# A change to a kernel

A Trainium2 kernel in raw Bass. Each change is traced through the code before it is run; then its result is given, and at the end why.

## The inputs

From the reference program:

~~~python
D_MODEL = 1024
BATCH = 1
SEQ = 512
DEPTH = 1
HEAD_DIM = 64
N_BRANCHES = 4
BRANCH_WIDTH = D_MODEL // 4
A_HEADS = BRANCH_WIDTH // HEAD_DIM
A_PATTERNS = ((128, 1), (512, 4), (2048, 16))
A_BLOCK = 128
B_HEADS = BRANCH_WIDTH // HEAD_DIM
B_LATENT = D_MODEL // 16
IDX_HEADS = 8
IDX_DIM = 32
TOPK_MAX = 256
TOPK_DIV = 4
Q_BLOCK = 128
C_HEADS = 4
C_KEY_DIM = 32
C_VAL_DIM = BRANCH_WIDTH // C_HEADS
C_GATE_RANK = 16
C_GATE_TAU = 16.0
C_CHUNK = 64
D_HEADS = 4
D_HEAD_SIZE = BRANCH_WIDTH // D_HEADS
D_DECAY_RANK = 16
D_ICLR_RANK = 16
D_GATE_RANK = 32
D_GN_EPS = 64e-5
D_IN_WIDTH = 3 * BRANCH_WIDTH + D_DECAY_RANK + D_ICLR_RANK + D_GATE_RANK
RPB_BUCKETS = 32
RPB_MAX_DIST = 2048
RPB_HEADS = A_HEADS + B_HEADS
MOE_GROUPS = 4
MOE_PER_GROUP = 8
MOE_EXPERTS = MOE_GROUPS * MOE_PER_GROUP
MOE_TOPK = 2
MOE_HIDDEN = 256
DN_ALPHA = (2 * DEPTH) ** 0.25
DN_BETA = (8 * DEPTH) ** -0.25
LN_EPS = 1e-5
IN_WIDTH = sum(w for _, w in IN_SPLITS)
DEPTH_2 = 2
GRID_W = 64
def setup_inputs(seed=0):
    out = dict(first_inputs(seed))
    for name, value in second_inputs(seed + 1).items():
        if name != "x":
            out[name + "_2"] = value
    return out
def setup_inputs(seed=0):
    import zlib
    import numpy as np
    out = dict(_drawn_inputs(seed))
    spreads = {}
    factors = {'b_kv_gain': 3.473,
     'c_norm_gain': 3.212,
     'd_w2': 3.517,
     'd_a0': 3.596,
     'd_k_k': 8.0,
     'd_k_a': 3.297,
     'd_gn_w': 4.162,
     'd_gn_b': 8.0,
     'router_g_bias': 6.278,
     'router_e_bias': 6.493,
     'norm_mem_g_2': 8.0,
     'ret_norm_g_2': 6.73,
     'pool_scale_2': 4.256,
     'na_q_norm_g_2': 8.0,
     'na_k_norm_g_2': 8.0,
     'na_rpb_2': 56.615,
     'mem_q_norm_g_2': 8.0,
     'mem_k_norm_g_2': 8.0,
     'norm_ffn_g_2': 2.965}
    for name, (base, spread) in spreads.items():
        noise = np.random.default_rng([zlib.crc32(name.encode()), seed]).standard_normal(out[name].shape)
        drawn = base * np.exp(spread * noise) if base else spread * noise
        out[name] = __import__('jax').numpy.asarray(drawn.astype(out[name].dtype))
    for name, factor in factors.items():
        out[name] = (out[name] * factor).astype(out[name].dtype)
    return out
~~~

## The kernel

This version passes the check below. Parts that the changes do not touch are left out, as marked.

~~~python
import math
from contextlib import ExitStack, contextmanager
import numpy as np
import concourse.bass as bass
from concourse import mybir
F32 = mybir.dt.float32
F32R = mybir.dt.float32r
ALU = mybir.AluOpType
ACT = mybir.ActivationFunctionType
AX = mybir.AxisListType
SEQ, D, FF, LAYERS, EXPERTS = 512, 1024, 2816, 2, 32
KT = D // 128
CHUNK = 2048
SLOTS = 2
# ... lines 15 to 21 left out
FIRST_CHUNKS = 37
MOE_CHUNKS = 3
LAYER_CHUNKS = 68
CHUNKS = FIRST_CHUNKS + EXPERTS * MOE_CHUNKS + LAYERS * LAYER_CHUNKS
ROWS = 64
OVERFLOW = 2 * (-(-(2 * SEQ // (ROWS + 1)) // 2))
BASE_PASSES, OVER_PASSES = EXPERTS // 2, OVERFLOW // 2
PASSES = BASE_PASSES + OVER_PASSES
PASS_ORDER = [("over", n // 3) if n % 3 == 2 else ("base", 2 * (n // 3) + n % 3) for n in range(PASSES)]
PLACE = {p: n for n, p in enumerate(PASS_ORDER)}
PASS_CHUNKS = 6
# ... lines 33 to 54 left out
class Kernel:
    def __init__(self, nc, dram):
        self.nc, self.dram, self.tensors = nc, dram, 0
class Order:
    def __init__(self, engine, sem):
        self.engine, self.sem, self.n = engine, sem, 0
    def __call__(self, instruction):
        instruction.then_inc(self.sem, 1)
        self.n += 1
        self.engine.wait_ge(self.sem, self.n)
class Stream:
    def __init__(self, nc, ctx, dram):
        self.dram = dram
        self.raw = ctx.enter_context(nc.sbuf_tensor("w_raw", [128, SLOTS, CHUNK], F32))
# ... lines 69 to 72 left out
        self.split = ctx.enter_context(nc.semaphore("w_split"))
# ... lines 74 to 88 left out
    def load(self, sp, upto=None):
        for c in range(self.n_loaded, self.to_load if upto is None else upto):
            if c >= SLOTS:
                sp.wait_ge(self.split, self.turn + (c - SLOTS + 1))
            sp.dma_start(self.raw[:, c % SLOTS, :], self.dram[self.turn + (self.skipped + c), :, :]).then_inc(
                self.loaded[c % SLOTS], 16)
        self.n_loaded = max(self.n_loaded, self.to_load)
    def divide(self, pool, upto=None):
        upto = self.to_split if upto is None else upto
        for c in range(self.n_split, upto):
# ... lines 99 to 102 left out
            pool.tensor_tensor(self.hi[:, s, :], self.raw[:, s, :], self.zero[:, 0:1].to_broadcast([128, CHUNK]),
                               ALU.add).then_inc(self.rounded, 1)
            pool.wait_ge(self.rounded, self.turn + (c + 1))
            pool.tensor_tensor(self.lo[:, s, :], self.raw[:, s, :], self.hi[:, s, :].bitcast(F32),
                               ALU.subtract).then_inc(self.split, 1)
        self.n_split = upto
    def round(self, act, c):
# ... lines 110 to 113 left out
        act.activation(self.hi[:, s, :], self.raw[:, s, :], ACT.Copy).then_inc(self.rounded, 1)
    def subtract(self, engine, upto=None):
        upto = self.to_split if upto is None else upto
        for c in range(self.n_split, upto):
            s = c % SLOTS
            engine.wait_ge(self.rounded, self.turn + (c + 1))
            engine.tensor_tensor(self.lo[:, s, :], self.raw[:, s, :], self.hi[:, s, :].bitcast(F32),
# ... lines 121 to 155 left out
class EarlyGates:
# ... lines 157 to 164 left out
    def load(self, sp, chunk):
        sp.dma_start(self.k.ws.raw[:, chunk % 2, :], self.k.ws.dram[self.first + chunk, :, :]).then_inc(
            self.loaded[chunk % 2], 16)
    def begin(self, sp):
        sp.dma_start(self.x[:, :, :], self.k.dram["xT"]).then_inc(self.x_in, 16)
        for chunk in range(2):
            self.load(sp, chunk)
    def fill(self, pe, n):
        if self.blocks == 0:
            pe.wait_ge(self.x_in, 16)
        for b in range(self.blocks, self.blocks + n):
# ... lines 176 to 182 left out
            mm = pe.matmul(self.k.bank[self.banks[j]][:, :], self.k.ws.raw[:, c % 2, 128 * (b % 16):128 * (b % 16) + 128],
# ... lines 184 to 214 left out
        engines = (nc.sync, nc.scalar, nc.vector, nc.tensor, nc.gpsimd)
# ... lines 216 to 233 left out
def split_start(k):
    names = ("zeroed", "consts_in", "x_in", "rounded_x", "split_x")
    def scalar(act, zeroed, consts_in, x_in, rounded_x, split_x):
        act.dma_start(k.res[:, :, :], k.dram["xT"]).then_inc(x_in, 16)
# ... lines 238 to 241 left out
        act.dma_start(k.consts[:, :], k.dram["consts"][:, 0:KEPT]).then_inc(consts_in, 16)
        act.dma_start(k.first_consts[:, :], k.dram["consts"][:, KEPT:CONSTS]).then_inc(consts_in, 16)
        act.dma_start(k.par1[:, :], k.dram["params1"]).then_inc(consts_in, 16)
        act.dma_start(k.mats1[:, :], k.dram["mats1"]).then_inc(consts_in, 16)
# ... lines 246 to 267 left out
def project(k, tiles, out, token_major, moving=None, n_moving=SEQ, first=None, aside=None):
    ws = k.ws
# ... lines 270 to 274 left out
    with stage(k, "product_ready", "product_copied", "rows_ready", "rows_copied", *first_names, *aside_names) as (
# ... lines 276 to 278 left out
        def _(sp):
            if "sync" in first_run:
                first_run["sync"](sp, *first_sems)
            if "loads" in aside_run:
                aside_run["loads"](sp, *aside_sems)
# ... lines 284 to 339 left out
def norm_programs(k, src, gain, bias, eps, mean, buffers, hi=None, lo=None, out=None, n=SEQ, loads=()):
# ... lines 341 to 345 left out
    def sync(sp, summed, mean_ready, centred, squared, square_used, log_ready, rstd_ready, scaled,
             rounded, tile_done, order, loads_in):
        for dst, from_dram in loads:
# ... lines 349 to 362 left out
    def scalar(act, summed, mean_ready, centred, squared, square_used, log_ready, rstd_ready, scaled,
# ... lines 364 to 374 left out
        if hi is not None:
            if loads:
                act.wait_ge(loads_in, 16 * len(loads))
# ... lines 378 to 381 left out
    def vector(dve, summed, mean_ready, centred, squared, square_used, log_ready, rstd_ready, scaled,
# ... lines 383 to 390 left out
        if loads:
            dve.wait_ge(loads_in, 16 * len(loads))
# ... lines 393 to 434 left out
    ws = k.ws
# ... lines 436 to 585 left out
    ws = k.ws
# ... lines 587 to 780 left out
def distance_bias(k, bias_dram, rows, tab, out):
    names = ("rows_in", "bias_ready", "bias_copied", "bias_stored")
    def loads(sp, rows_in, *_):
        sp.dma_start(rows[0:34, :], k.dram["dist_rows"]).then_inc(rows_in, 16)
        sp.dma_start(tab[0:34, :], k.dram["rpb"]).then_inc(rows_in, 16)
# ... lines 786 to 803 left out
    return names, dict(loads=loads, scalar=scalar, tensor=tensor, vector=vector)
# ... lines 805 to 927 left out
def mixers_ab(k, pj, av, bias_dram):
# ... lines 929 to 932 left out
    with memory(k, low_t=(4, 128), kv_t=(4, 128), strips=(4, STRIP)) as (lowt, kvt, strips):
# ... lines 934 to 938 left out
        units, loads = [], []
        for head in range(8):
            loads.append((strips[:, head % 4, :],
# ... lines 942 to 957 left out
        attention(k, units, [yb[:, p, :] for p in range(4)], yb[:, 4:8, :], strip_loads=loads, gates=k.gates)
# ... lines 959 to 1094 left out
def mixer_d(k, pj, av, cv):
# ... lines 1096 to 1110 left out
    with memory(k, tl=(SEQ,), zs=(2, 4)) as (tl, zs):
# ... lines 1112 to 1252 left out
        pairs = lambda rows: [rows[:, t:t + 2, :].rearrange("p a n -> p (a n)") for t in (0, 2)]
        free = cg + [wk[8], wk[9], rs[0], rs[1], low, pj[:, V, :], pj[:, V + 1, :]] + pairs(av) + pairs(cv)
# ... lines 1255 to 1271 left out
    before = lambda c, n: SETS * (c // 2) + n
# ... lines 1273 to 1438 left out
                    last = dve.tensor_tensor(ln["pq"][:, :, 0:128], ln["ed"][:, :, :], wide("ident", 4), ALU.add)
                elif n == 1:
                    for p in range(2):
                        m = bank[2 + p][:, :].rearrange("p (h g t) -> p h g t", h=2, g=2)
                        hs = slice(p, 4, 2)
                        step(dve.tensor_tensor(ln["nt"][:, hs, :], m[:, :, 0, :], wide("up", 2), ALU.mult))
                        last = dve.tensor_tensor(ln["ki"][:, hs, :], m[:, :, 1, :], wide("up_diag", 2), ALU.mult)
                        if p == 0:
                            step(last)
                elif n == 2:
                    last = dve.tensor_tensor(ln["pq"][:, :, 128:256], ln["el"][:, :, :], four(bank[0][:, :]), ALU.add)
                elif n == 3:
                    last = grow(ln["pq2"], ln["pq"], bank[2:4])
                elif n == 4:
                    last = grow(ln["pq"], ln["pq2"], bank[2:4])
                elif n == 5:
                    last = grow(ln["pq2"], ln["pq"], bank[2:4])
                elif n == 6:
                    for p in range(2):
                        last = dve.tensor_tensor(ln["bi"][:, p:4:2, :],
                                                 bank[2 + p][:, 0:256].rearrange("p (h t) -> p h t", h=2),
                                                 wide("up_diag", 2), ALU.mult)
                        if p == 0:
                            step(last)
                elif n == 7:
                    last = dve.tensor_copy(ln["s2"][:, :, :], four(bank[2][:, :]))
                elif n <= 11:
                    last = dve.tensor_tensor(ln["x"], ln["x"], four(bank[0][:, :]), ALU.add)
                elif n == 12:
                    last = dve.tensor_copy(ln["rr"].rearrange("p (h v) -> p h v", h=4)[:, 0:4:2, :],
                                           bank[1][:, 0:128].rearrange("p (h v) -> p h v", h=2))
                elif n == 13:
                    last = dve.tensor_copy(ln["uu"], bank[3][:, 0:256])
                else:
                    b = bank[2][:, 0:128].rearrange("p (a t) -> p a t", a=2)
                    if c:
                        step(dve.tensor_tensor(z[:, :, :], z[:, :, :], b, ALU.add))
                    else:
                        step(dve.tensor_copy(z[:, :, :], b))
                    step(dve.tensor_scalar(z[:, 0, :], z[:, 0, :], zs[:, 0, c:c + 1], None, ALU.mult))
                    last = dve.tensor_scalar(z[:, 1, :], z[:, 1, :], zs[:, 1, c:c + 1], None, ALU.mult)
                last.then_inc(taken[c % 2], 1)
def moe(k, gain1, bias1, gain2, bias2):
    ws = k.ws
    c0 = FIRST_CHUNKS - EARLY_CHUNKS
    expert0 = FIRST_CHUNKS
    assert ws.n_loaded == c0 and ws.n_split == c0 and ws.blocks == 16 * c0
    ws.skipped, ws.limit = EARLY_CHUNKS + EXPERTS * MOE_CHUNKS, None
    ws.plan(0)
    ws.to_load = c0 + SLOTS
    ident, ones, up, numbers = const(k, "ident"), const(k, "ones"), const(k, "up"), const(k, "count")
    route_bias = k.mats1[:, 512:548]
    four = lambda name: const(k, name).rearrange("p (q e) -> p q e", q=4)
    norm_names = norm_programs(k, k.res, gain1, bias1, k.eps[:, 0:1], True, (None,) * 5, out=k.res)[0]
    with memory(k, ring=(8, CHUNK), work=(13 * SEQ,), xt=(3, KT * 128), xtm=(4, D),
                router=(KT, 36), lg=(4, 36), pick=(4, 4), m=(4, 8), le=(4, 32), wide=(4, 32), hot=(2, 4, 32),
                gates=(2, 4), mask=(4, 32), rank=(4, 32), per=(4, 32), cmp=(OVERFLOW, 32), at=(8, 8),
                slot=(2, PASSES), weight_row=(MOE_CHUNKS, OVERFLOW), stats=(4, 12), moments=(4, 4), ids=("i", 2, PASSES),
                weight_ids=("i", MOE_CHUNKS, OVERFLOW)) as (
            ring, work, xt, xtm, router, lg, pick, m, le, wide, hot, gates, mask, rank, per, cmp, at, slot,
            weight_row, stats, moments, ids, weight_ids), \
            stage(k, "router_in", "logits_ready", "exp_ready", "best_ready", "rows_turned", "rows_out", "rows_stored",
                  "mask_ready", "ranks_ready", "places_ready", "slots_ready", "weights_placed", "ids_ready", "vector_order",
                  *(f"chunk_in{n}" for n in range(2 * PASS_CHUNKS)), "g_used", "x_cleared",
                  "x_turned", "x_low", "x_high", "silu_ready", "mixed", "turned",
                  "turned_copied", "y_ready", "y_low", "y_high", "picked_in0", "picked_in1", "picked_in2", "picked_in3", "summed_y",
                  "rstd_done", "normed", "back_turned", "res_ready", "res_ready2", "tail_square_used", "tail_log_ready", "squared_rows", "params_in", *norm_names, drained=True) as (
                block, router_in, logits_ready, exp_ready, best_ready, rows_turned, rows_out, rows_stored,
                mask_ready, ranks_ready, places_ready, slots_ready, weights_placed, ids_ready, order,
                chunk_in0, chunk_in1, chunk_in2, chunk_in3, chunk_in4, chunk_in5, chunk_in6, chunk_in7, chunk_in8,
                chunk_in9, chunk_in10, chunk_in11, g_used, x_cleared,
                x_turned, x_low, x_high, silu_ready, mixed, turned,
                turned_copied, y_ready, y_low, y_high, picked_in0, picked_in1, picked_in2, picked_in3, summed_y,
                rstd_done, normed, back_turned, res_ready, res_ready2, square_used, log_ready, squared_rows, params_in, *norm_sems):
        nrm = work[:, :].rearrange("p (a n) -> p a n", n=SEQ)
        norm = norm_programs(k, k.res, gain1, bias1, k.eps[:, 0:1], True,
                             (nrm[:, 0:2, :], nrm[:, 0:3, :], nrm[:, 3, :], nrm[:, 4, :], nrm[:, 5:13, :]),
                             out=k.res)[1]
        half_of_res = lambda a: k.res[:, 4 * a:4 * a + 4, :].rearrange("p a n -> p (a n)")
        slots = [ws.raw[:, 0, :], ws.raw[:, 1, :], *(ring[:, n, :] for n in range(8)), half_of_res(0), half_of_res(1)]
# ... lines 1519 to 1525 stand in the diff
        y_rows = [work[:, D * s:D * s + D] for s in (3, 4)]
        small = [work[:, 5 * D + 256 * s:5 * D + 256 * s + 256] for s in range(6)]
        silu, mid, hid = small[0:2], small[2:4], small[4:6]
        first_y = [ring[:, 2, 0:D], ring[:, 2, D:2 * D], x_rows[0], x_rows[1]]
        second_y = [ring[:, 0, 0:D], ring[:, 0, D:2 * D], ring[:, 1, 0:D], ring[:, 1, D:2 * D]]
        row_hot = [work[:, 3 * D + 128 * n:3 * D + 128 * n + 128] for n in range(8)]
        block_hot = [work[:, 4 * D + PASSES * n:4 * D + PASSES * n + PASSES] for n in range(8)]
        squares = [work[:, D * n:D * n + D].rearrange("p (t n) -> p t n", n=128) for n in (2, 3)]
        halves = [slice(0, SEQ), slice(SEQ, 2 * SEQ)]
        tile = lambda t: slice(128 * t, 128 * t + 128)
        side_rows = [slice(ROWS * s, ROWS * s + ROWS) for s in range(2)]
        columns_of = lambda t, side: slice(128 * t + ROWS * side, 128 * t + ROWS * side + ROWS)
        column = [n if kind == "base" else BASE_PASSES + n for kind, n in PASS_ORDER]
        last_even = PASSES - 2
        assert PASSES % 2 == 0
        def wait_chunk(engine, b, part, side):
            kind, n = PASS_ORDER[b]
            if kind == "over":
# ... lines 1544 to 1550 stand in the diff
            elif b >= 2:
                engine.wait_ge(y_ready, 2 * (b - 2) + 2)
        @block.sync
        def _(sp):
# ... lines 1555 to 1566 stand in the diff
                sp.dma_start(k.rows_dram[128 * q:128 * q + 128, :], xtm[:, q, :]).then_inc(rows_stored, 16)
            sp.wait_ge(rows_turned, 8)
# ... lines 1569 to 1577 stand in the diff
            for q in range(4):
                for p, y in ((0, first_y), (1, second_y)):
                    r = SEQ * p + 128 * q
                    sp.dma_start(y[q], k.picked_dram[r:r + 128, :]).then_inc(picked_in[q], 16)
            ws.to_load = c0 + SLOTS + 1
            ws.load(sp)
            sp.dma_start(k.par2[:, :], k.dram["params2"][0, :, :]).then_inc(params_in, 16)
            sp.wait_ge(params_in, 16)
        @block.gpsimd
        def _(pool):
            weight_rows = ws.dram.rearrange("c p n -> (c p) n")
            def gather(b):
                if b < 3:
                    if b == 0:
                        pool.wait_ge(x_cleared, 1)
                        pool.wait_ge(ids_ready, 1)
                        pool.wait_ge(rows_stored, 64)
                else:
                    pool.wait_ge(x_turned, 2 * b - 4)
                pool.indirect_dma_start(x_rows[b % 3], None, k.rows_dram,
                                        bass.IndirectOffsetOnAxis(ids[:, 0, column[b]:column[b] + 1], 0),
                                        bounds_check=SEQ - 1, oob_is_err=False).then_inc(gathered[b % 3], 16)
            def load_over(b):
                for part in range(MOE_CHUNKS):
                    wait_released(pool, b, part)
                    for side in range(2):
                        o = PASS_ORDER[b][1] + OVER_PASSES * side
                        pool.indirect_dma_start(slots[buffer_of(b, part, side)], None, weight_rows,
                                                bass.IndirectOffsetOnAxis(weight_ids[:, part, o:o + 1], 0),
                                                bounds_check=128 * (expert0 + MOE_CHUNKS * EXPERTS) - 1,
                                                oob_is_err=False).then_inc(over_in[2 * part + side], 16)
            def scatter(b):
                pool.wait_ge(y_low, b + 1)
                pool.wait_ge(y_high, b + 1)
                pool.indirect_dma_start(k.picked_dram, bass.IndirectOffsetOnAxis(ids[:, 1, column[b]:column[b] + 1], 0),
                                        y_rows[b % 2], None, bounds_check=2 * SEQ - 1,
                                        oob_is_err=False).then_inc(scattered[b % 2], 16)
            for b in range(3):
                gather(b)
            pool.wait_ge(weights_placed, 1)
            for b in range(PASSES):
                if b + 3 < PASSES:
                    gather(b + 3)
                if b + 2 < PASSES and PASS_ORDER[b + 2][0] == "over":
                    load_over(b + 2)
                scatter(b)
            ws.divide(pool)
        @block.tensor
        def _(pe):
            norm["tensor_start"](pe, *norm_sems)
            pe.wait_ge(router_in, 16)
            for t in range(KT):
                norm["tensor"](pe, t, *norm_sems)
                for q in range(4):
                    last = pe.matmul(k.bank[4 + q][:, 0:36], k.res[:, t, tile(q)], router[:, t, :], start=t == 0,
                                     stop=t == KT - 1)
            last.then_inc(logits_ready, 1)
            for n in range(8):
                if n >= 2:
                    pe.wait_ge(rows_out, n - 1)
                for t in range(4):
                    last = pe.transpose(k.bank[2 + n % 2][:, tile(t)], k.res[:, 4 * (n % 2) + t, tile(n // 2)], ident)
                last.then_inc(rows_turned, 1)
            pe.wait_ge(mask_ready, 1)
            for q in range(4):
                for r in range(q):
                    pe.matmul(k.bank[0][:, 32 * q:32 * q + 32], ones, mask[:, r, :], start=r == 0, stop=False)
                pe.matmul(k.bank[0][:, 32 * q:32 * q + 32], up, mask[:, q, :], start=q == 0, stop=True)
            for q in range(4):
                last = pe.matmul(k.bank[1][:, 0:32], ones, mask[:, q, :], start=q == 0, stop=q == 3)
            last.then_inc(ranks_ready, 1)
            pe.wait_ge(places_ready, 2)
            for n in range(8):
                last = pe.matmul(k.bank[4][:, 0:PASSES], row_hot[n], block_hot[n], start=n == 0, stop=n == 7)
            last.then_inc(slots_ready, 1)
            def gate_up(b):
                out = k.bank[b % 2]
                for part in range(2):
                    for side in range(2):
                        wait_chunk(pe, b, part, side)
                    pe.wait_ge((x_low, x_high)[part], b + 1)
                    for t in range(4 * part, 4 * part + 4):
                        for side in range(2):
                            g = slots[buffer_of(b, part, side)]
                            last = pe.matmul(out[side_rows[side], :], xt[:, b % 3, columns_of(t, side)],
                                             g[:, SEQ * (t % 4):SEQ * (t % 4) + SEQ], start=t == 0, stop=t == KT - 1)
                    last.then_inc(g_used, 1)
# ... lines 1665 to 1673 left out
            def down(b):
                pe.wait_ge(turned_copied, b + 1)
                for side in range(2):
                    wait_chunk(pe, b, 2, side)
# ... lines 1678 to 1680 left out
                for half in range(2):
                    for u in range(2):
                        for side in range(2):
                            d = slots[buffer_of(b, 2, side)]
                            last = pe.matmul(k.bank[4 + half][side_rows[side], :], hid[b % 2][:, columns_of(u, side)],
# ... lines 1686 to 1723 left out
        def _(act):
# ... lines 1725 to 1727 left out
            def rows_low(b):
                act.wait_ge(x_turned, 2 * b + 1)
                if b >= 3:
                    act.wait_ge(g_used, 2 * (b - 3) + 1)
# ... lines 1732 to 1748 left out
            for b in range(PASSES):
                act.wait_ge(g_used, 2 * b + 2)
# ... lines 1751 to 1788 left out
        def _(dve):
# ... lines 1790 to 1830 left out
            rk, ob, ex, turn, row, blk, side, spans = (at[:, j, :] for j in range(8))
# ... lines 1832 to 1864 left out
            step(dve.tensor_scalar(side, blk, float(BASE_PASSES), None, ALU.is_ge))
# ... lines 1866 to 1868 left out
            step(dve.tensor_tensor(row, row, side, ALU.add))
            step(dve.scalar_tensor_tensor(blk, side, -float(BASE_PASSES), blk, ALU.mult, ALU.add))
# ... lines 1871 to 1891 left out
            for part in range(MOE_CHUNKS):
                step(dve.tensor_scalar(weight_row[:, part, :], owner, 128.0 * MOE_CHUNKS,
                                       128.0 * (expert0 + part) + NOWHERE, ALU.mult, ALU.add))
            dve.tensor_scalar(weight_ids[:, :, :], weight_row[:, :, :], const(k, "ids")[:, 0:1], None, ALU.add).then_inc(
                weights_placed, 1)
            def rows_high(b):
                dve.wait_ge(x_turned, 2 * b + 2)
                if b >= 3:
                    dve.wait_ge(g_used, 2 * (b - 3) + 2)
# ... lines 1901 to 1935 left out
def prepare(k, i, par, eps, pj, rv, nv, mk, mv, work, lgam, bias_dram):
    ws = k.ws
# ... lines 1938 to 1943 left out
    tables = k.dram["tables"]
# ... lines 1945 to 1954 left out
    with memory(k, made=(2, 512), tab=(60,), rcol=(4,), region=(4 * n_pad,), memh=("r", KT, 256),
# ... lines 1956 to 1959 left out
        half_names, halves = halve_programs(k, lambda t: par("mix", t), lambda engine, t: None)
        with stage(k, "mats_in", "mem_in", "tables_in", "strips_in", "share_in", "tab_in", "sel_in0", "sel_in1",
# ... lines 1962 to 1975 left out
            def select_rows(engine, c):
                engine.dma_start(made[64:96, c % 2, :], k.dram["na_rows"][:, 512 * c:512 * c + 512]).then_inc(
                    sel_in[c % 2], 16)
            @block.sync
            def _(sp):
                sp.dma_start(region[:, 0:2048], k.dram["memT"].rearrange("p t n -> p (t n)")).then_inc(mem_in, 16)
                sp.dma_start(tab[64:96, :], k.dram["na_rpb"][i, :, :]).then_inc(tab_in, 16)
# ... lines 1983 to 1986 left out
                sp.dma_start(k.mats2[:, :], k.dram["mats2"][i, :, :]).then_inc(mats_in, 16)
# ... lines 1988 to 2262 left out
def retention(k, pj, rv, decays, loads):
    with memory(k, wsc=(2, 4, SEQ)) as wsc:
        with stage(k, "scores_ready", "scores_used", "out_ready", "out_copied", "silu_done", "loads_in") as (
                block, scores_ready, scores_used, out_ready, out_copied, silu_done, loads_in):
            @block.sync
            def _(sp):
                for dst, src in loads:
                    sp.dma_start(dst, src).then_inc(loads_in, 16)
                sp.wait_ge(loads_in, 16 * len(loads))
# ... lines 2272 to 2320 left out
def layer(k, i, bias_dram, out):
    par = lambda n, j=0: k.par2[:, P2[n] + j:P2[n] + j + 1]
    eps = k.eps[:, 1:2]
    with memory(k, yb=(KT, SEQ)) as k.yb:
# ... lines 2325 to 2349 left out
        merge_and_feed_forward(k, lambda t: par("ffn", t), lambda t: par("mix", t), eps,
                               k.dram["params2"][i + 1, :, :], out)
def merge_and_feed_forward(k, gain, next_gain, eps, next_params, out):
    ws = k.ws
# ... lines 2354 to 2356 left out
    with memory(k, ha=("r", nf, SEQ), hb=("r", nf, SEQ)) as (fh, fl):
        yh, yl, mh, ml = fh[:, 0:KT, :], fh[:, KT:2 * KT, :], fl[:, 0:KT, :], fl[:, KT:2 * KT, :]
        sig, part, silu = k.yb[:, 0:3, :], k.yb[:, 3:5, :], k.yb[:, 5:7, :]
# ... lines 2360 to 2378 left out
        with stage(k, "gate_ready", "gate_scaled", "sigmoid_ready", "branch_ready", "banks_free", "branch_rounded",
# ... lines 2380 to 2390 left out
            halves = halve_programs(k, gain, lambda engine, t: engine.wait_ge(out_added, t + 1))[1]
            next_halves = halve_programs(k, next_gain, lambda engine, t: engine.wait_ge(down_added, t + 1))[1]
# ... lines 2393 to 2541 left out
    ws = k.ws
# ... lines 2543 to 2548 left out
def build(nc, dram):
    with ExitStack() as ctx:
        k = Kernel(nc, dram)
        k.bank = [ctx.enter_context(nc.psum_tensor(f"bank{b}", [128, 512], F32)) for b in range(8)]
        k.ws = Stream(nc, ctx, dram["weights"])
        k.gathered = [ctx.enter_context(nc.semaphore(f"gathered{n}")) for n in range(3)]
        k.over_in = [ctx.enter_context(nc.semaphore(f"over_in{n}")) for n in range(PASS_CHUNKS)]
# ... lines 2556 to 2566 left out
        k.ws.limit = PROJECT_CHUNKS
        k.rstd = k.mats1[:, 0:SEQ]
        with halves_of_activations(k), memory(k, yb=(KT, SEQ), first_consts=(CONSTS - KEPT,)) as (k.yb, k.first_consts):
# ... lines 2570 to 2581 left out
            with halves_of_weights(k):
                merge(k, ALPHA, k.dram["xT"], EARLY, gate_dram, tail)
# ... lines 2584 to 2589 left out
        for i in range(LAYERS):
            layer(k, i, grid_dram, k.dram["outT"] if i == LAYERS - 1 else None)
# ... lines 2592 to 2772 left out
def kernel(**inputs):
# ... lines 2774 to 2777 left out
    dram = {k: nc.dram_tensor(k, x.shape, F32, kind="ExternalInput").ap() for k, x in arrays.items()}
    dram["outT"] = nc.dram_tensor("outT", (128, 8, SEQ), F32, kind="ExternalOutput").ap()
    build(nc, dram)
# ... lines 2781 to 2783 left out
~~~

## The check

Each version is built for the chip and then run in the instruction-level simulator with its race detector on. The run must end, and the outputs must be finite and agree with the reference within bounds. A version can fail by a data race, a semaphore race, a deadlock, NaN or inf, wrong values, a read of memory that it has not written, or a refusal by the build. The simulator fills memory that was never written with NaN and refuses most reads of bytes that still belong to an earlier tile.

## Change 1, to the kernel above

~~~diff
--- before.py
+++ after.py
@@ -1519,7 +1519,8 @@
         chunk_in = [chunk_in0, chunk_in1, chunk_in2, chunk_in3, chunk_in4, chunk_in5, chunk_in6, chunk_in7, chunk_in8,
                     chunk_in9, chunk_in10, chunk_in11]
         over_in = k.over_in
-        buffer_of = lambda b, part, side: PASS_CHUNKS * (b % 2) + 2 * part + side
+        buffer_of = lambda b, part, side: PASS_CHUNKS * (b % 2) + (2 * side + part if part < 2 else 4 + side)
+        pairs = {0: ws.raw[:, 0:2, :], 2: ring[:, 0:2, :], 6: ring[:, 4:6, :], 8: ring[:, 6:8, :]}
         gathered, scattered = k.gathered, k.scattered
         picked_in = [picked_in0, picked_in1, picked_in2, picked_in3]
         x_rows = [work[:, D * s:D * s + D] for s in range(3)]
@@ -1544,7 +1545,7 @@
                 engine.wait_ge(over_in[2 * part + side], 16 * (n + 1))
             else:
                 loads = sum(PASS_ORDER[a][0] == "base" for a in range(b % 2, b + 1, 2))
-                engine.wait_ge(chunk_in[buffer_of(b, part, side)], 16 * loads)
+                engine.wait_ge(chunk_in[buffer_of(b, 0 if part < 2 else 2, side)], 16 * loads)
         def wait_released(engine, b, part):
             if b >= 2 and part < 2:
                 engine.wait_ge(g_used, 2 * (b - 2) + part + 1)
@@ -1555,12 +1556,15 @@
             def load(b, part):
                 wait_released(sp, b, part)
                 for side in range(2):
-                    e = PASS_ORDER[b][1] + BASE_PASSES * side
-                    n = buffer_of(b, part, side)
-                    sp.dma_start(slots[n], ws.dram[expert0 + MOE_CHUNKS * e + part, :, :]).then_inc(chunk_in[n], 16)
+                    c = expert0 + MOE_CHUNKS * (PASS_ORDER[b][1] + BASE_PASSES * side)
+                    n = buffer_of(b, 0 if part < 2 else 2, side)
+                    if part < 2:
+                        sp.dma_start(pairs[n], ws.dram[c:c + 2, :, :].rearrange("c p n -> p c n")).then_inc(chunk_in[n], 16)
+                    else:
+                        sp.dma_start(slots[n], ws.dram[c + 2, :, :]).then_inc(chunk_in[n], 16)
             sp.dma_start(router[:, :, :], k.dram["router"]).then_inc(router_in, 16)
             assert PASS_ORDER[0][0] == PASS_ORDER[1][0] == "base"
-            for b, part in ((0, 0), (0, 1), (0, 2), (1, 0), (1, 1)):
+            for b, part in ((0, 1), (0, 2), (1, 1)):
                 load(b, part)
             for q in range(4):
                 sp.wait_ge(rows_out, 2 * q + 2)
@@ -1569,9 +1573,9 @@
             load(1, 2)
             for b in range(2, PASSES):
                 if PASS_ORDER[b][0] == "base":
-                    for part in range(MOE_CHUNKS):
+                    for part in (1, 2):
                         load(b, part)
-            sp.wait_ge(g_used, 2 * last_even + 1)
+            sp.wait_ge(g_used, 2 * last_even + 2)
             ws.load(sp)
             for s in range(2):
                 sp.wait_ge(scattered[s], 16 * ((PASSES + 1 - s) // 2))
~~~

### Trace

1. The diff, hunk by hunk.
   - `buffer_of` is renumbered for parts 0 and 1. A new dictionary `pairs` holds views of `ws.raw` and `ring`.
   - `wait_chunk` takes the semaphore of `buffer_of(b, 0 ...)` for parts 0 and 1.
   - `load` moves two chunks in one DMA per side for part 1, and one chunk for part 2.
   - The opening list of loads becomes (0,1), (0,2), (1,1).
   - The pass loop runs parts (1, 2).
   - The wait before `ws.load(sp)` rises by one.

2. Constants. `OVERFLOW` is 2 * ceil(15 / 2) = 16, since 1024 // 65 = 15. So `OVER_PASSES` = 8, `PASSES` = 24 and `last_even` = 22. Passes 2, 5, 8, ..., 23 are "over" and the others "base". Pass 22 is base 15 and pass 23 is over 7.

3. The map. `slots` is raw 0, raw 1, ring 0 to 7, then the two halves of `k.res`.
   - Even b: side 0 takes 0 (part 0) and 1 (part 1), side 1 takes 2 and 3, and part 2 takes 4 and 5.
   - Odd b: 6, 7; 8, 9; then 10 and 11.
   
   The twelve numbers are distinct. Part 2 keeps its old numbers.

4. Do the views in `pairs` cover the slots that PE reads? Key 0 is `ws.raw[:, 0:2, :]`, slots 0 and 1. Key 2 is `ring[:, 0:2, :]`, slots 2 and 3. Key 6 is `ring[:, 4:6, :]`, slots 6 and 7, because ring index is slot minus 2. Key 8 is `ring[:, 6:8, :]`, slots 8 and 9. The keys used, `buffer_of(b, 0, side)`, are exactly 0, 2, 6, 8. All four views match.

5. Do the right bytes reach them? `c = expert0 + MOE_CHUNKS * (...)` is an expert's first chunk. `ws.dram[c:c + 2, :, :].rearrange("c p n -> p c n")` gives [128, 2, 2048], and the destination has that shape with partitions in dim 0. Chunk c lands in slot n (part 0) and c+1 in slot n+1 (part 1). PE reads `slots[buffer_of(b, part, side)]`, which is n + part. Part 2 reads `c + 2`, as the old `+ part` did. The last base pass uses experts 15 and 31, so c+2 stays inside the expert chunks.

6. Is the new DMA operand legal? Both sides are F32, the issuer is SP, and the last dimension is 2048 contiguous elements. The SBUF side steps partitions only in dim 0, which the Trainium skill's DMA page demands. A row is 8 KiB and there are 256 rows per DMA, far below that page's limit of 65,535 descriptors per engine. Nothing here stops the build.

7. Is the semaphore count right? `chunk_in[0]`, `[2]`, `[6]`, `[8]` receive 16 per base pass of their parity; `[4]`, `[5]`, `[10]`, `[11]` likewise for part 2. First trips: b = 0 gives `loads` = 1, wait 16; b = 1 the same on 6 and 8. Pass 4: even base passes 0 and 4 (2 is over), so the wait is 32, and two DMAs have been issued. Pass 22: even base passes are 0, 4, 6, 10, 12, 16, 18, 22, so 128 from eight DMAs. Semaphores 1, 3, 7, 9 are no longer incremented, and `wait_chunk` no longer selects them.

8. Can an increment of the next load satisfy a wait early, now that parts 0 and 1 wait on one semaphore? In `gate_up(b)` both parts wait on the same value. The next DMA on that semaphore is for a later pass of the same parity, issued after `wait_released(sp, b, 1)`, that is `g_used >= 2 * (b - 2) + 2`. That count comes after pass b-2's part 1 matmuls, hence after both waits. For b = 4 the wait is 6, three passes complete, pass 0's waits among them. The increments and waits stay ordered.

9. Does the paired DMA overwrite a slot still being read? It writes part 0 and part 1 buffers, whose last readers are the two parts of `gate_up(b - 2)`. The condition is 2(b-2)+2, with `last.then_inc(g_used, 1)` after each part. The Trainium skill's TensorE page says matmuls complete in program order, so the increment on `last` covers all matmuls before it. Pass 3 waits for 4, pass 4 for 6, pass 22 for 42. Had it kept part 0's value, slot 1 would be exposed; `load(b, 1)` passes part 1, so it is not.

10. The over passes use the new map without altered lines. `load_over` for part 0 waits for `g_used` 2(b-2)+1 and writes slots 0 and 2 (even) or 6 and 8 (odd). Those are precisely what part 0 of pass b-2 read under the same map. Part 1 waits one more and writes 1 and 3 or 7 and 9. For b = 2: wait 1 then slots 0, 2; wait 2 then slots 1, 3. `over_in[2 * part + side]` is indexed alike by writer and waiter. For over 1 (pass 5) part 0 waits for `g_used` 7, after pass 2's wait of 16, so its increment cannot run ahead.

11. A base pass after an over pass, b = 4: SP waits for `g_used` 6, which PE raises only after its `over_in` waits in pass 2. Thus the indirect DMAs landed before the rewrite.

12. Could the later release of part 0 close a cycle? SP at pass 3 waits for `g_used` 4, then `y_ready` 4; nothing else that PE needs for passes 0 to 2 sits behind those waits, since (0,*), (1,1) and (1,2) were issued earlier. Pass 2's weights come from the pool queue, gated by `g_used` 1, 2 and `y_ready` 2. Each SP wait depends only on pass b-2, and gate-up of b-2 precedes its down product, which SP had to await anyway.

13. The start. The old first five loads wrote slots 0 to 9; the new three write 0, 1, 2, 3, then 4, 5, then 6 to 9: the same set. `load(1, 2)` with slots 10 and 11 still follows `sp.wait_ge(rows_turned, 8)`, so `k.res` is read out first.

14. The end. `ws.load(sp)` refills raw 0 and raw 1, now read by part 0 and part 1 of side 0. The wait becomes 46 of 48, after both parts of pass 22; pass 23 uses slots 6 to 11. The old value 45 would have left raw 1 under part 1, and the diff raises it. `second_y` on ring 0 and 1 and `first_y` on ring 2 are filled after all `scattered` counts, which follow every pass.

15. Weighing. The riskiest new access is the paired DMA rewriting both part buffers, closed by `wait_released(sp, b, 1)`; next is the refill of `ws.raw`, closed by `2 * last_even + 2`. Left-out PE lines around `down` could order passes differently, but the printed waits hold for any order consistent with the earlier ones. No fault was found, so the forecast is a pass.

Verdict before the run: it passes the check (chance of passing: 93 in 100).

### Result

The version passed the check. It also gave the right result on a Trainium2 chip.

## Why change 1 passed

A near version failed with a data race:

~~~text
RaceCondition: Single-core race (core 0)
WRITE(w_raw) without proper synchronization with prior op READ(w_raw) which is PE instruction #3173, but this WRITE is only synchronized with PE instructions through #3172. The current op is SDMA packets on HWDGE queue of SP (qSPDynamicHW) engines 0,1,2,3,4,5,6,7,8,9,10,11,12,13,14,15 (#137 on engine 0).
Prior Instruction I-7386 :  PE Matmult wait:S[x_high]>=23 out=[dt.float32@bank0_set:[[512, 64], [1, 512]]] in=[dt.float32@w_raw_set+2048:[[4096, 128], [1, 512]], dt.float32@xt_62_set+1536:[[3072, 128], [1, 64]]] start_tensor_calc=False stop_tensor_calc=False tile_size=(128, 64) tile_position=(0, 0) 
[cut]
~~~

From that version to this one:

~~~diff
--- before.py
+++ after.py
@@ -1576,5 +1576,5 @@
                     for part in (1, 2):
                         load(b, part)
-            sp.wait_ge(g_used, 2 * last_even + 1)
+            sp.wait_ge(g_used, 2 * last_even + 2)
             ws.load(sp)
             for s in range(2):
~~~

The place most easily broken is the hand-back of the two weight slots to `ws.load(sp)` after the last even pass. `PASSES` is 24, so `last_even` is 22. Before the change, slots 0 and 1 (`ws.raw`) both held part 0, one per side, and `2 * last_even + 1` = 45 covered both. Under the new `buffer_of`, slot 0 holds part 0 and slot 1 holds part 1 of side 0. PE raises `g_used` to 45 after part 0 of pass 22 and to 46 after part 1, so `sp.wait_ge(g_used, 2 * last_even + 2)` is needed.

The near version kept 45. Its message names the pair: a write of `w_raw` from the SP queue against a matmul waiting on `x_high` >= 23, which is pass 22, part 1. That matmul reads `w_raw_set+2048`, slot 1, and writes bank 0 with xt offset 1536 (22 % 3 = 1, t = 4). The write is ordered only through #3172.

Inside the loop, `wait_released(sp, b, 1)` does the same work: the paired DMA waits for 2(b-2)+2 before it rewrites both slots. The rule comes from the code and the message: a reload of slots that PE reads must be ordered after the last matmul that reads any of them.

The trace in hindsight. The forecast was right. Step 14 decided it: it recomputed the release as 46 of 48 and said 45 would leave raw 1 under part 1, which is the pair that the near version's message reports. Step 9 made the matching check for the paired DMA inside the loop. Step 15 noted that left-out lines around `down` could order passes differently and judged that the printed waits would still hold; the pass settles that doubt for this build in the simulator, and the reported chip run gave the right result.

To carry over. When a change renumbers which buffer holds which part, recompute every wait that releases those buffers, including the one after the loop that hands them to another loader.
